# A change to a kernel

A Trainium2 kernel in Tile. Each change is traced through the code before it is run; then its result is given, and at the end why.

## The inputs

From the reference program:

~~~python
D_MODEL = 2048
BATCH = 1
SEQ = 256
DEPTH = 2
HEAD_DIM = 128
MIX_WIDTH = D_MODEL
GDN_HEADS = MIX_WIDTH // (2 * HEAD_DIM)
GDN_WIDTH = GDN_HEADS * HEAD_DIM
LRU_WIDTH = MIX_WIDTH - GDN_WIDTH
LRU_BLOCK = HEAD_DIM
LRU_BLOCKS = LRU_WIDTH // LRU_BLOCK
FOX_HEADS = MIX_WIDTH // (2 * HEAD_DIM)
FOX_WIDTH = FOX_HEADS * HEAD_DIM
MOBA_HEADS = (MIX_WIDTH - FOX_WIDTH) // HEAD_DIM
MOBA_WIDTH = MOBA_HEADS * HEAD_DIM
CONV_WIDTH = 4
GDN_CHUNK = 64
LRU_C = 8.0
FOX_Q_BLOCK = 128
MOBA_BLOCK = 256
MOBA_TOPK = 3
MOBA_Q_CHUNK = 16
ROPE_THETA = 500000.0
ROPE_DIM = HEAD_DIM // 4
D_FF = ((8 * D_MODEL + 3 * 256 - 1) // (3 * 256)) * 256
NORM_EPS = 1e-6
N_EVEN = (DEPTH + 1) // 2
N_ODD = DEPTH // 2
AB_SIZES = (GDN_WIDTH, GDN_WIDTH, GDN_WIDTH, GDN_WIDTH, GDN_HEADS, GDN_HEADS, LRU_WIDTH, LRU_WIDTH)
AB_IN = 4 * GDN_WIDTH + 2 * GDN_HEADS + 2 * LRU_WIDTH
CD_SIZES = (FOX_WIDTH, FOX_WIDTH, FOX_WIDTH, FOX_HEADS, MOBA_WIDTH, MOBA_WIDTH, MOBA_WIDTH)
~~~

The reference program's inputs, by name, type and shape:

~~~text
x: float32 [1, 256, 2048]
ab_norm: float32 [1, 2048]
ab_w_in: float32 [1, 2048, 6160]
ab_conv_qkv: float32 [1, 4, 3072]
ab_a_log: float32 [1, 8]
ab_dt_bias: float32 [1, 8]
ab_out_norm: float32 [1, 128]
ab_lru_conv_w: float32 [1, 4, 1024]
ab_lru_conv_b: float32 [1, 1024]
ab_lru_wa: float32 [1, 8, 128, 128]
ab_lru_ba: float32 [1, 1024]
ab_lru_wx: float32 [1, 8, 128, 128]
ab_lru_bx: float32 [1, 1024]
ab_lru_lambda: float32 [1, 1024]
ab_w_out: float32 [1, 2048, 2048]
cd_norm: float32 [1, 2048]
cd_w_in: float32 [1, 2048, 6152]
cd_f_bias: float32 [1, 8]
cd_w_out: float32 [1, 2048, 2048]
ffn_norm: float32 [2, 2048]
ffn_w_gate: float32 [2, 2048, 5632]
ffn_w_up: float32 [2, 2048, 5632]
ffn_w_down: float32 [2, 5632, 2048]
final_norm: float32 [2048]
~~~

## The kernel

This version passes the check below. Parts that the changes do not touch are left out, as marked.

~~~python
import concourse.bass as bass
from concourse import mybir
from concourse.mybir import dt
F32, F32R, I32 = dt.float32, dt.float32r, dt.int32
AF = mybir.ActivationFunctionType
ALU = mybir.AluOpType
AX = mybir.AxisListType
PSUM = bass.MemoryType.PSUM
D = 2048
T = 256
NK = D // 128
NH = 8
FF = 5632
NJ = FF // 128
NB = FF // 512
EPS = 1e-6
SCALE = 128 ** -0.5
_COLS = [("n0", 16), ("n1", 16), ("n2", 16), ("n3", 16), ("cq", 96), ("cl", 32), ("clb", 8),
         ("lba", 8), ("lbx", 8), ("lam", 8), ("on", 1), ("alog", 8), ("dtb", 8), ("fb", 8)]
COL, _o = {}, 0
for _n, _w in _COLS:
    COL[_n] = (_o, _o + _w)
    _o += _w
NCOL = _o
_TABS = [("ident", 128), ("e16", 16), ("e8", 8), ("ones", 128), ("vm", 128), ("u", 128), ("mz", 128), ("mneg", 128), ("mb", 128),
         ("ml", 32), ("i16", 16), ("half", 2)]
TAB, _o = {}, 0
for _n, _w in _TABS:
    TAB[_n] = (_o, _o + _w)
    _o += _w
NTAB = _o
NTAB0 = 152
HB = 8
class Phase:
    def tile(self, *a, **k):
        return self.pool.tile(*a, **k)
def body(tc, A, out):
    nc = tc.nc
    PE, S, V, G = nc.tensor, nc.scalar, nc.vector, nc.gpsimd
    from contextlib import ExitStack
    es = ExitStack()
    pool = lambda name, bufs, **kw: es.enter_context(tc.tile_pool(name=name, bufs=bufs, **kw))
    cst = pool("cst", 1)
    res = pool("res", 1)
    wr = pool("wr", 3)
    wh = pool("wh", 4)
    wl = pool("wl", 3)
    acc = pool("acc", 4, space=PSUM)
    msp = pool("msp", 4, space=PSUM)
    mx, ogp = Phase(), Phase()
    loads, more = [0], []
    def phase(mixer):
        st = ExitStack()
        sub = lambda name, bufs: st.enter_context(tc.tile_pool(name=name, bufs=bufs))
        ogp.pool = sub("og" if mixer else "hid", 3 if mixer else 1)
        mx.pool = sub("mx" if mixer else "fx", 1)
        more[:] = [] if mixer else [1]
        loads[0] = -12
        return st
    def ms(shape, name):
        return msp.tile(shape, F32, tag="ms", name=name)
    h = res.tile([128, 2, D], F32, name="h")
    X = res.tile([128, NK, 2, T], F32R, name="X", tag="X")
    tab = cst.tile([128, NTAB], F32, name="tab")
    col = cst.tile([128, NCOL], F32, name="col")
    nc.sync.dma_start(col[:, 0:16], A["col"][:, 0:16])
    wz = h[:, 0, 0:256]
    V.memset(wz, 0.0)
    S.activation(wz[:, 0:1], wz[:, 1:2], AF.Copy)
    Pz = ms([128, 256], "Pz")
    for _ in range(6):
        PE.matmul(Pz, wz[:, 128:256], wz[:, 0:256], start=True, stop=True)
    tb = {n: tab[:, a:b] for n, (a, b) in TAB.items()}
    cl = {n: col[:, a:b] for n, (a, b) in COL.items()}
    def rsqrt(y, x, tmp):
        V.tensor_scalar(out=tmp.bitcast(I32), in0=x.bitcast(I32), scalar1=1, scalar2=None, op0=ALU.logical_shift_right)
        V.tensor_scalar(out=y.bitcast(I32), in0=tmp.bitcast(I32), scalar1=-1, scalar2=0x5F3759DF,
                        op0=ALU.mult, op1=ALU.add)
        for _ in range(3):
            V.tensor_tensor(out=tmp, in0=y, in1=y, op=ALU.mult)
            V.scalar_tensor_tensor(out=tmp, in0=tmp, scalar=-0.5, in1=x, op0=ALU.mult, op1=ALU.mult)
            V.scalar_tensor_tensor(out=y, in0=tmp, scalar=1.5, in1=y, op0=ALU.add, op1=ALU.mult)
    def log1p_exp_negabs(y, x, n, name):
        u = mx.tile([128, n], F32, name=name + "_u", tag="sm", bufs=12)
        z = mx.tile([128, n], F32, name=name + "_z", tag="sm", bufs=12)
        z2 = mx.tile([128, n], F32, name=name + "_z2", tag="sm", bufs=12)
        V.scalar_tensor_tensor(out=u, in0=x, scalar=-1.0, in1=x, op0=ALU.mult, op1=ALU.min)
# ... lines 88 to 91 left out
        V.tensor_tensor(out=z, in0=z, in1=u, op=ALU.mult)
        V.tensor_tensor(out=z2, in0=z, in1=z, op=ALU.mult)
        V.tensor_scalar(out=y, in0=z2, scalar1=2.0 / 19, scalar2=2.0 / 17, op0=ALU.mult, op1=ALU.add)
# ... lines 95 to 97 left out
        V.tensor_tensor(out=y, in0=y, in1=z, op=ALU.mult)
    tasks, done = [], set()
    count = [0]
    def start(gen, pace=2):
        if next(gen, tasks) is not tasks:
            tasks.append([count[0], gen, pace])
    def step(t):
        tasks.remove(t)
        if next(t[1], tasks) is not tasks:
            tasks.append([count[0], *t[1:]])
    def run(gen):
        while True:
            try:
                next(gen)
            except StopIteration as e:
                return e.value
    def need(what):
        while what not in done:
            step(tasks[0])
    def finish():
        while tasks:
            step(tasks[0])
    def tick():
        count[0] += 1
        n = 0
        for t in list(tasks):
            if count[0] - t[0] >= t[2] and n < 2:
                step(t)
                n += 1
    def load(src):
        loads[0] += 1
        if more and loads[0] > 0 and loads[0] % 4 == 0:
            raw = mx.tile([128, 1024], F32, name="raw4", tag="raw4", bufs=1)
        else:
            raw = wr.tile([128, 1024], F32, name="raw")
        nc.sync.dma_start(raw, src)
        return raw
    def split(raw):
        hi = wh.tile([128, 1024], F32R, name="whi")
        lo = wl.tile([128, 1024], F32R, name="wlo")
        S.copy(hi, raw)
        V.tensor_sub(lo, raw, hi.bitcast(F32))
        return hi, lo
    def unit(src):
        return split(load(src))
    def wstat(src, wide=False, mid=None):
        n = 2 if wide else 1
        P = acc.tile([128, n, T], F32, name="Pw", tag="acc")
        for u in range(2):
            hi, lo = (t.rearrange("p (k n) -> p k n", n=128) for t in unit(src[u]))
            for kk in range(8):
                k = 8 * u + kk
                if wide:
                    PE.matmul(P.rearrange("p a b -> p (a b)"), hi[:, kk], X[:, k].rearrange("p a b -> p (a b)"),
                              start=k == 0, stop=False)
                else:
                    PE.matmul(P[:, 0], hi[:, kk], X[:, k, 0], start=k == 0, stop=False)
                    PE.matmul(P[:, 0], hi[:, kk], X[:, k, 1], start=False, stop=False)
                PE.matmul(P[:, 0], lo[:, kk], X[:, k, 0], start=False, stop=k == NK - 1)
            if u == 1 and mid:
                mid()
            tick()
        return P if wide else P[:, 0]
    def first(srcs, w):
        xt = ogp.tile([128, NK, T], F32, name="xt", tag="og")
        Ps = [ms([128, T], "Pw") for _ in srcs]
        for q in range(4):
            ks, c = slice(4 * q, 4 * q + 4), slice(q % 2 * 512, q % 2 * 512 + 512)
            nc.sync.dma_start(xt[:, ks], A["xt"][:, ks])
            if q % 2 == 0:
                ws = [(wr.tile([128, 1024], F32, name="raw"), wh.tile([128, 1024], F32R, name="whi"),
                       wl.tile([128, 1024], F32R, name="wlo")) for _ in srcs]
            for i, (raw, _, _) in enumerate(ws):
                nc.sync.dma_start(raw[:, c], srcs[i][q // 2][:, c])
            if q == 0:
                nc.sync.dma_start(tab[:, 0:NTAB0], A["tab"][:, 0:NTAB0])
                nc.sync.dma_start(col[:, 16:], A["col"][:, 16:])
            for k in range(4 * q, 4 * q + 4):
                S.activation(X[:, k, 0], xt[:, k], AF.Copy, scale=w[:, k:k + 1])
                V.scalar_tensor_tensor(out=X[:, k, 1], in0=xt[:, k], scalar=w[:, k:k + 1], in1=X[:, k, 0].bitcast(F32),
                                       op0=ALU.mult, op1=ALU.subtract)
            for P, (raw, hi, lo) in zip(Ps, ws):
                S.copy(hi[:, c], raw[:, c])
                V.tensor_sub(lo[:, c], raw[:, c], hi[:, c].bitcast(F32))
                hi, lo = (t.rearrange("p (k n) -> p k n", n=128) for t in (hi, lo))
                for k in range(4 * q, 4 * q + 4):
                    PE.matmul(P, hi[:, k % 8], X[:, k, 0], start=k == 0, stop=False)
                    PE.matmul(P, hi[:, k % 8], X[:, k, 1], start=False, stop=False)
                    PE.matmul(P, lo[:, k % 8], X[:, k, 0], start=False, stop=k == NK - 1)
        return Ps
    def scaled(P, name, scale=1.0, tag="t1", bufs=5):
        a = mx.tile([128, T], F32, name=name, tag=tag, bufs=bufs)
        S.copy(a, P[:, 1])
        V.tensor_tensor(out=a, in0=P[:, 0], in1=a, op=ALU.add)
        if scale == 1.0:
            V.tensor_tensor(out=a, in0=a, in1=nrm["rb"], op=ALU.mult)
        else:
            V.scalar_tensor_tensor(out=a, in0=a, scalar=scale, in1=nrm["rb"], op0=ALU.mult, op1=ALU.mult)
        return a
    def xstat(xk, srcs, tail=0):
        Ps = [acc.tile([128, 512], F32, name=f"Px{t}", tag="acc") for t in range(2)]
        n = len(srcs) * 2
        held = []
        for u, src in enumerate(srcs):
            w = [t.rearrange("p (k n) -> p k n", n=512) for t in unit(src)]
            held.append((u, w))
            if u < len(srcs) - tail:
                todo, held = [(u, w, (0, 1))], []
            elif u < len(srcs) - 1:
                continue
            else:
                todo = [(*x, (t,)) for t in range(2) for x in held]
            for u1, (hi, lo), tt in todo:
                for kk in range(2):
                    k = 2 * u1 + kk
                    x = xk(k)
                    for t in tt:
                        ts = slice(t * 128, (t + 1) * 128)
                        PE.matmul(Ps[t], x[:, 0, ts], hi[:, kk], start=k == 0, stop=False)
                        PE.matmul(Ps[t], x[:, 0, ts], lo[:, kk], start=False, stop=False)
                        PE.matmul(Ps[t], x[:, 1, ts], hi[:, kk], start=False, stop=k == n - 1)
            tick()
        return Ps
    ssp = res.tile([128, 2, 4], F32, name="ssp")
    nrm = {}
    def sumsq(g, *ts):
        for t in ts or range(2):
            j = mx.tile([128, 512], F32, name="junk", tag="t2", bufs=4)
            S.activation(j, h[:, t, g * 512:(g + 1) * 512], AF.Square, accum_out=ssp[:, t, g:g + 1])
    def to_x(g, w, late=False):
        if late:
            yield
        for kt in range(4 * g, 4 * g + 4):
            P = ms([128, T], "Pt")
            for t in range(2):
                PE.transpose(P[:, t * 128:(t + 1) * 128], h[:, t, kt * 128:(kt + 1) * 128], tb["ident"])
            S.activation(X[:, kt, 0], P, AF.Copy, scale=w[:, kt:kt + 1])
            V.scalar_tensor_tensor(out=X[:, kt, 1], in0=P, scalar=w[:, kt:kt + 1], in1=X[:, kt, 0].bitcast(F32),
                                   op0=ALU.mult, op1=ALU.subtract)
    def rstd():
        x = mx.tile([128, 2], F32, name="rx", tag="sm", bufs=12)
        tmp = mx.tile([128, 2], F32, name="rt", tag="sm", bufs=12)
        rs = res.tile([128, 2], F32, name="rs", tag="rs", bufs=2)
        V.tensor_reduce(out=x, in_=ssp, axis=AX.X, op=ALU.add)
        V.tensor_scalar(out=x, in0=x, scalar1=1.0 / D, scalar2=EPS, op0=ALU.mult, op1=ALU.add)
        rsqrt(rs, x, tmp)
        nrm["rs"] = rs
    def rstd_rows():
        rs = nrm["rs"]
        dg = mx.tile([128, 2, 128], F32, name="dg", tag="t1", bufs=5)
        P = ms([128, 2, 128], "Prb")
        for t in range(2):
            V.tensor_scalar_mul(dg[:, t], tb["ident"], rs[:, t:t + 1])
            PE.matmul(P[:, t], tb["ones"], dg[:, t], start=True, stop=True)
        rb = res.tile([128, T], F32, name="rb", tag="rb", bufs=1)
        S.copy(rb, P.rearrange("p a b -> p (a b)"))
        nrm["rb"] = rb
    def out_proj(xk, srcs4, then=None, tail=0):
        for g in range(4):
            Ps = xstat(xk, srcs4(g), tail if g == 3 else 0)
            for t in range(2):
                hs = h[:, t, g * 512:(g + 1) * 512]
                V.tensor_tensor(out=hs, in0=Ps[t], in1=hs, op=ALU.add)
            if then:
                then(g)
    def norm_then(w):
        def f(g):
            sumsq(g)
            start(to_x(g, w, late=True))
            if g == 3:
                finish()
        return f
    def total(a, b, name):
        t = mx.tile([128, 1024], F32, name=name, tag="T", bufs=3)
        V.tensor_tensor(out=t, in0=a, in1=b, op=ALU.add)
        hi = mx.tile([128, 1024], F32R, name="thi", tag="thi", bufs=2)
        lo = mx.tile([128, 1024], F32R, name="tlo", tag="tlo", bufs=2)
        S.copy(hi, t)
        V.tensor_sub(lo, t, hi.bitcast(F32))
        return t, (hi, lo)
    def combine(x4):
        f = mx.tile([128, 4, T], F32, name="cf", tag="cf", bufs=1)
        c = mx.tile([128, 4, 2, 128], F32, name="cc4", tag="cc4", bufs=1)
        r = mx.tile([128, 2, 4, 2, 128], F32R, name="comb", tag="comb", bufs=2)
        V.tensor_tensor(out=f, in0=x4[:, :, 0].bitcast(F32), in1=x4[:, :, 1].bitcast(F32), op=ALU.add)
        a11, a21, a12, a22 = (f[:, 2 * j:2 * j + 2, t * 128:(t + 1) * 128] for j in range(2) for t in range(2))
        for i, (x, y) in enumerate(((a21, a22), (a21, a11), (a22, c[:, 1]), (a12, c[:, 2]))):
            V.tensor_tensor(out=c[:, i], in0=x, in1=y, op=ALU.subtract)
        S.copy(r[:, 0], c)
        V.tensor_tensor(out=r[:, 1], in0=c, in1=r[:, 0].bitcast(F32), op=ALU.subtract)
        return r
    class Bank:
        def __init__(self, t, n):
            self.t, self.n, self.i = t, n, 0
        def add(self, A, B):
            hi, lo = (t.rearrange("p (k n) -> p k n", n=512) for t in B)
            for kk in range(2):
                xh, xl = A(kk)
                PE.matmul(self.t, xh, hi[:, kk], start=self.i == kk == 0, stop=False)
                PE.matmul(self.t, xh, lo[:, kk], start=False, stop=False)
                PE.matmul(self.t, xl, hi[:, kk], start=False, stop=kk == 1 and self.i == self.n - 1)
            self.i += 1
    def block(src, x, comb, nd, hooks, tail=0, lead=2):
        plain = [(i, u) for m in range(nd) if m not in comb for u in (2 * m, 2 * m + 1) for i in range(2)]
        n, ns = len(plain) // 2, len(comb)
        F = [[Bank(acc.tile([128, 512], F32, name=f"F{t}{i}", tag="acc"), n + (ns if t * i == 0 else 0)) for i in range(2)]
             for t in range(2)]
        M = [Bank(ms([128, 512], f"M{j}"), ns) for j in range(4)]
        def xs(k, t):
            return [x(k)[:, j, t * 128:(t + 1) * 128] for j in range(2)]
        def seven(m):
            c = comb[m]()
            cx = lambda i: lambda kk: [c[:, j, i, kk] for j in range(2)]
            q = lambda j, t: lambda kk: xs(4 * m + 2 * j + kk, t)
            b11 = load(src(0, 2 * m))
            M[0].add(q(0, 0), split(b11))
            yield
            b12 = load(src(1, 2 * m))
            t, w = total(b11, b12, "T1")
            M[1].add(cx(0), w)
            yield
            b22 = load(src(1, 2 * m + 1))
            F[0][1].add(cx(3), split(b22))
            yield
# ... lines 322 to 325 left out
            yield
            b21 = load(src(0, 2 * m + 1))
            F[0][0].add(q(1, 0), split(b21))
            yield
            F[1][0].add(q(1, 1), total(t, b21, "T4")[1])
            yield
        def ends():
            c1, v, w5, w7 = (mx.tile([128, 512], F32, name=f"e{i}", tag=f"e{i}", bufs=1) for i in range(4))
            S.copy(c1, M[0].t)
            for o, a, b, op in ((v, M[2], c1, ALU.subtract), (w5, M[1], v, ALU.add), (v, M[3], v, ALU.add), (w7, M[3], w5, ALU.add)):
                V.tensor_tensor(out=o, in0=a.t, in1=b, op=op)
            return [[c1, w5], [v, w7]]
        sevens = [s for m in comb for s in [seven(m)] for _ in range(7)]
        trail = 3 if nd > 3 else 2
        gaps = max(len(plain) - lead - trail, 1)
        held, e, k = [], None, 0
        for j, (i, u) in enumerate(plain):
            if j in hooks:
                hooks[j]()
            w = unit(src(i, u))
            held.append((i, u, w))
            if j < len(plain) - tail:
                todo, held = [(*held[0], (0, 1))], []
            elif j < len(plain) - 1:
                continue
            else:
                todo = [(*y, (t,)) for t in range(2) for y in held]
            for i1, u1, w1, tt in todo:
                for t in tt:
                    F[t][i1].add(lambda kk: xs(2 * u1 + kk, t), w1)
            tick()
            while k < len(sevens) and k < (j - lead + 2) * len(sevens) // gaps:
                next(sevens[k])
                k += 1
                if k == len(sevens):
                    e = ends()
        return [[y.t for y in f] for f in F], e
    def ffn(L, then, fin=None):
        gu, dn = A[f"gu{L}"], A[f"dn{L}"]
        todo, cx, ch = [], {}, {}
        def turn():
            hid, j, t, a = todo.pop(0)
            P = ms([128, 4, 128], "Ph")
            for i in range(4):
                PE.transpose(P[:, i], a[:, i * 128:(i + 1) * 128], tb["ident"])
            d = hid[:, 4 * j:4 * j + 4, :, t * 128:(t + 1) * 128]
            S.copy(d[:, :, 0], P)
            V.tensor_tensor(out=d[:, :, 1], in0=P, in1=d[:, :, 0].bitcast(F32), op=ALU.subtract)
        b = 0
        for piece in (4, 4, 3):
            hid = ogp.tile([128, 16, 2, T], F32R, name="hid", tag="hid")
            for j in range(piece):
                hooks = {2: turn, 3: turn} if todo else {}
                if b == 0:
                    hooks[4] = lambda: cx.update({0: combine(X[:, 0:4])})
                    hooks[8] = rstd
                if j == 1:
                    hooks[5] = lambda: ch.update({0: combine(hid[:, 0:4])})
                F, e = block(lambda i, u: gu[b, u, i], lambda k: X[:, k], {0: lambda: cx[0]}, 4, hooks, lead=2 if b else 5)
                a = [mx.tile([128, 512], F32, name=f"fa{t}", tag="fa", bufs=4) for t in range(2)]
                for t in range(2):
# ... lines 387 to 412 left out
    def small_proj(src, n):
        raw = mx.tile([128, NK, n], F32, name="sraw", tag="t1", bufs=5)
        nc.sync.dma_start(raw, src)
        w = mx.tile([128, NK, 2, n], F32R, name="sw2", tag="t2", bufs=4)
        S.copy(w[:, :, 0], raw)
        V.tensor_sub(w[:, :, 1], raw, w[:, :, 0].bitcast(F32))
        P = ms([2 * n, 2 * T], "Ps")
# ... lines 420 to 422 left out
        sp = mx.tile([2 * n, 2, T], F32, name="sp", tag="t2", bufs=4)
        S.copy(sp.rearrange("p a b -> p (a b)"), P)
        yield
        Q = ms([128, 2, n], "Psq")
# ... lines 427 to 430 left out
        o = mx.tile([128, 2, n], F32, name="so", tag="so", bufs=1)
# ... lines 432 to 434 left out
    def conv(P, w, bias=None):
        x = mx.tile([128, T], F32, name="cx", tag="cx", bufs=2)
        if len(P.shape) == 3:
            S.copy(x, P[:, 1])
            V.tensor_tensor(out=x, in0=P[:, 0], in1=x, op=ALU.add)
            P = x
        V.tensor_tensor(out=x, in0=P, in1=nrm["rb"], op=ALU.mult)
        c = mx.tile([128, T], F32, name="cv", tag="cv", bufs=4)
# ... lines 443 to 450 left out
    def mixer0():
        W = A["w0w"]
        beta = mx.tile([128, 2, NH], F32, name="beta")
        gg = mx.tile([128, 2, NH], F32, name="gg")
        eG = mx.tile([128, 2, 2, NH], F32, name="eG")
        neG = mx.tile([128, NH], F32, name="neG")
        def gates():
            yield
            ba = yield from small_proj(A["w0s"], 16)
            S.activation(beta, ba[:, :, 0:NH], AF.Sigmoid)
            ea = mx.tile([128, NH], F32, name="ea")
            S.activation(ea, cl["alog"], AF.Exp)
            xa = mx.tile([128, 2, NH], F32, name="xa", tag="sm", bufs=12)
            for t in range(2):
                V.tensor_tensor(out=xa[:, t], in0=ba[:, t, NH:], in1=cl["dtb"], op=ALU.add)
            xaf, ggf = (t.rearrange("p a b -> p (a b)") for t in (xa, gg))
            yield from log1p_exp_negabs(ggf, xaf, 16, "sp")
            V.scalar_tensor_tensor(out=ggf, in0=xaf, scalar=0.0, in1=ggf, op0=ALU.max, op1=ALU.add)
            for t in range(2):
                V.scalar_tensor_tensor(out=gg[:, t], in0=gg[:, t], scalar=-1.0, in1=ea, op0=ALU.mult, op1=ALU.mult)
            for _ in range(3):
                yield
            Pc = ms([128, 2, 16], "Pcum")
            PE.matmul(Pc[:, 0], tb["u"], ggf, start=True, stop=True)
            PE.matmul(Pc[:, 1], tb["vm"], ggf, start=True, stop=True)
            S.activation(eG.rearrange("p a b c -> p a (b c)"), Pc, AF.Exp)
            V.tensor_scalar_mul(neG, eG[:, 0, 1], -1.0)
            done.add("gates")
        c8 = mx.tile([128, 8], F32, name="c8")
        def lru_rate():
            nl = mx.tile([128, 16], F32, name="nl", tag="nl", bufs=1)[:, 0:8]
            V.tensor_scalar_mul(nl, cl["lam"], -1.0)
            yield from log1p_exp_negabs(c8, nl, 8, "sl")
            V.scalar_tensor_tensor(out=c8, in0=nl, scalar=0.0, in1=c8, op0=ALU.max, op1=ALU.add)
            V.tensor_scalar_mul(c8, c8, 8.0)
            done.add("rate")
        lsc = []
        HS = mx.tile([128, 8, T], F32, name="HS", tag="hs", bufs=1)
        def lru_tile(n, P, lw):
            R, XI = lsc[0][:, 0], lsc[0][:, 1]
            xc = conv(P, cl["cl"][:, 4 * n:4 * n + 4], cl["clb"][:, n:n + 1])
            yield
            Pg = ms([128, 2, T], "Pgate")
            PE.matmul(Pg[:, 0], lw[:, 0], xc, start=True, stop=True)
            PE.matmul(Pg[:, 1], lw[:, 1], xc, start=True, stop=True)
            S.activation(R[:, n], Pg[:, 0], AF.Sigmoid, bias=cl["lba"][:, n:n + 1])
            S.activation(XI[:, n], Pg[:, 1], AF.Sigmoid, bias=cl["lbx"][:, n:n + 1])
            S.activation(R[:, n], R[:, n], AF.Copy, scale=c8[:, n:n + 1])
            V.tensor_tensor(out=XI[:, n], in0=XI[:, n], in1=xc, op=ALU.mult)
            done.add(f"lru{n}")
        def lru_scan():
# ... lines 502 to 504 left out
            R, XI = lsc[0][:, 0], lsc[0][:, 1]
# ... lines 506 to 512 left out
            for n in range(0, 10, 2):
                if n < 8:
                    a2 = mx.tile([128, 2, T], F32, name="a2", tag="t2", bufs=4)
# ... lines 516 to 533 left out
        def head_conv(hd, i, P, dst):
            c = conv(P, cl["cq"][:, 4 * (8 * i + hd):4 * (8 * i + hd) + 4])
            if dst is None:
                S.activation(c, c, AF.Silu)
                return c
            for ch in range(2):
                S.activation(dst[ch], c[:, ch * 128:(ch + 1) * 128], AF.Silu)
        def pair_task(pr):
# ... lines 542 to 545 left out
            x, tmp, r = (mx.tile([128, 2, 2, 2], F32, name=f"ss{i}", tag="sm", bufs=12) for i in range(3))
            decs = []
            for j, hd in enumerate(hds):
                qk = qks[hd]
                sq = mx.tile([128, 2, 2, 128], F32, name="sq", tag="t2", bufs=4)
                vg = mx.tile([128, 2, 128], F32, name="vg", tag="t1", bufs=5)
# ... lines 552 to 562 left out
                dec = mx.tile([128, 2, 128], F32, name="dec", tag="t1", bufs=5)
# ... lines 564 to 568 left out
            if h0 == 0:
                cols[gr] = mx.tile([128, 4, 2, 4], F32, name="cc", tag="cc", bufs=2)
# ... lines 571 to 576 left out
            for hh, (hd, dec) in enumerate(zip(hds, decs), h0):
# ... lines 578 to 581 left out
                vt = mx.tile([128, 2, 128], F32, name="vt", tag="vt", bufs=HB)
                kt = mx.tile([128, 128], F32, name="kt", tag="kt", bufs=HB)
# ... lines 584 to 591 left out
                if hh == 0:
                    mats[gr] = ogp.tile([128, 4, 8, 128], F32, name="gsc", tag="og")
# ... lines 594 to 606 left out
        def group_task(gr):
# ... lines 608 to 612 left out
            Xi = mx.tile([128, 8, 32], F32, name="Xi", tag="xi", bufs=1)
            Vc = mx.tile([128, 8, 32], F32, name="Vc", tag="t1", bufs=5)
            L = mx.tile([128, 8, 16], F32, name="L16", tag="l16", bufs=3)
            Xs = mx.tile([128, 8, 16], F32, name="X16", tag="l16", bufs=3)
            tmp = mx.tile([128, 8, 16], F32, name="tmp16", tag="l16", bufs=3)
            def to_px():
                for q in range(4):
                    s = slice(32 * q, 32 * q + 32)
                    V.transpose(out=Px[s, :, s], in_=Xi[s])
# ... lines 622 to 628 left out
            for l in range(1, 15):
# ... lines 630 to 633 left out
                V.tensor_tensor(out=Xs[:, :, 0:n], in0=Xs[:, :, 0:n], in1=tmp[:, :, 0:n], op=ALU.subtract)
                if l % 2 == 0 and l < 14:
                    yield
            for i in range(2):
                V.tensor_scalar_mul(Xi[:, :, 16 * i:16 * i + 16], Xs, tb["half"][:, i:i + 1])
            to_px()
            yield
            yield
            quarters = [slice(32 * i, 32 * i + 32) for i in range(4)]
            P1 = ms([128, 8, 32], "Pi1")
            for m in range(8):
                for s in quarters:
                    PE.matmul(P1[s, m], Cb[s, m, s], Xi[s, m], start=True, stop=True)
            V1 = mx.tile([128, 8, 32], F32, name="V1", tag="t1", bufs=5)
# ... lines 648 to 657 left out
            V1 = mx.tile([128, 8, 32], F32, name="V3", tag="t1", bufs=5)
            pairs = [(slice(b0, b0 + 32), slice(b0 + 32, b0 + 64)) for b0 in (0, 64)]
            for a, b in pairs:
                for m in range(8):
# ... lines 662 to 669 left out
            for a, b in pairs:
                V.tensor_scalar_mul(Px[a, :, b], P2[a], -1.0)
            Sst, outs = None, []
            cc = cols[gr]
            for ch in range(2):
                z = [heads[hd][1][:, ch] for hd in hds]
                yield
                if ch == 1:
                    zt = mx.tile([128, 4, 128], F32, name="zv", tag="t2", bufs=4)
                    Pks = ms([128, 4, 128], "Pks")
                    for hh, hd in enumerate(hds):
                        PE.matmul(Pks[:, hh], heads[hd][0][:, 0], Sst[:, hh], start=True, stop=True)
                    for hh, hd in enumerate(hds):
                        V.scalar_tensor_tensor(out=zt[:, hh], in0=Pks[:, hh], scalar=neG[:, hd:hd + 1],
                                               in1=z[hh], op0=ALU.mult, op1=ALU.add)
# ... lines 685 to 689 left out
                y = mx.tile([128, 4, 128], F32, name="y", tag="t2", bufs=4)
# ... lines 691 to 693 left out
                c1 = mx.tile([128, 4, 128], F32, name="c1", tag="t2", bufs=4)
# ... lines 695 to 703 left out
                if ch == 0:
                    PS = ms([128, 4, 128], "PS")
                    for hh, hd in enumerate(hds):
                        PE.matmul(PS[:, hh], heads[hd][2], y[:, hh], start=True, stop=True)
                    Sst = mx.tile([128, 4, 128], F32, name="Sst", tag="Sst", bufs=1)
# ... lines 709 to 712 left out
                o = mx.tile([128, 4, 128], F32, name="orw", tag="orw", bufs=2)
                S.copy(o, Po)
                if ch == 1:
                    yield
                    Pq = ms([128, 4, 128], "Pq")
                    for hh, hd in enumerate(hds):
                        PE.matmul(Pq[:, hh], heads[hd][0][:, 1], Sst[:, hh], start=True, stop=True)
                    for hh, hd in enumerate(hds):
                        V.scalar_tensor_tensor(out=o[:, hh], in0=Pq[:, hh], scalar=eG[:, 0, 1, hd:hd + 1], in1=o[:, hh],
                                               op0=ALU.mult, op1=ALU.add)
                outs.append(o)
            while gr not in zs:
                yield
            so = mx.tile([128, 2, 4], F32, name="sso", tag="sm", bufs=12)
            for ch, o in enumerate(outs):
                for hh in range(4):
                    j = mx.tile([128, 128], F32, name="junk2", tag="t2", bufs=4)
                    S.activation(j, o[:, hh], AF.Square, accum_out=so[:, ch, hh:hh + 1])
            yield
            r2 = mx.tile([128, 2, 4], F32, name="rq4b", tag="sm", bufs=12)
            r3 = mx.tile([128, 2, 4], F32, name="rq4c", tag="sm", bufs=12)
            V.tensor_tensor(out=so, in0=so, in1=cc[:, 0], op=ALU.mult)
            V.tensor_tensor(out=so, in0=so, in1=cc[:, 0], op=ALU.mult)
            V.tensor_scalar(out=so, in0=so, scalar1=1.0 / 128, scalar2=EPS, op0=ALU.mult, op1=ALU.add)
            rsqrt(r2, so, r3)
            V.tensor_tensor(out=r2, in0=r2, in1=cc[:, 0], op=ALU.mult)
            yield
            for ch, o in enumerate(outs):
                for hh, hd in enumerate(hds):
                    V.scalar_tensor_tensor(out=o[:, hh], in0=o[:, hh], scalar=r2[:, ch, hh:hh + 1],
                                           in1=zs[gr][:, ch, hh * 128:(hh + 1) * 128], op0=ALU.mult, op1=ALU.mult)
            if gr == 0:
                mats["O"] = ogp.tile([128, 8, 2, T], F32R, name="Od", tag="og")
            yield
            for ch, o in enumerate(outs):
                PT = ms([128, 4, 128], "PT")
                for hh in range(4):
                    PE.transpose(PT[:, hh], o[:, hh], tb["ident"])
                d = mats["O"][:, 4 * gr:4 * gr + 4, :, ch * 128:(ch + 1) * 128]
                S.activation(d[:, :, 0], PT, AF.Copy, scale=cl["on"][:, 0:1])
                V.scalar_tensor_tensor(out=d[:, :, 1], in0=PT, scalar=cl["on"][:, 0:1], in1=d[:, :, 0].bitcast(F32),
                                       op0=ALU.mult, op1=ALU.subtract)
            done.add(f"group{gr}")
        def zproj(zg):
            Ps = xstat(lambda k: X[:, k], [A["w0x"][zg, u] for u in range(8)])
            if zg == 1:
                need("group0")
            zsil = mx.tile([128, 2, 512], F32, name="zsil", tag="zs", bufs=1)
            for t in range(2):
                S.activation(zsil[:, t], Ps[t], AF.Silu, scale=nrm["rs"][:, t:t + 1])
            zs[zg] = zsil
        waiting, qks, vals = [], {}, {}
        def convs(n):
            for hd, which, P in [waiting.pop(0) for _ in waiting[:n]]:
                if hd not in qks:
                    qks[hd] = [mx.tile([128, 2, 128], F32, name=f"qk{ch}", tag=f"qk{ch}", bufs=(4, HB)[ch]) for ch in range(2)]
                c = head_conv(hd, (1, 0, 2)[which], P, [q[:, which] for q in qks[hd]] if which < 2 else None)
                if which == 2:
                    vals[hd] = c
                elif which == hd % 2 == 1:
                    start(pair_task(hd // 2))
        def ready():
            rstd_rows()
            start(gates())
        order = [(2 * p + i, which) for p in range(4) for i, which in ((0, 0), (0, 1), (1, 0), (1, 1), (0, 2), (1, 2))]
        tile_of = lambda hd, which: W[16 + 3 * hd + which]
        waiting += [(*o, P) for o, P in zip(order, first([tile_of(*o) for o in order[:3]], cl["n0"]))]
        for n, o in enumerate(order[3:]):
            waiting.append((*o, wstat(tile_of(*o), True, mid=ready if n == 1 else None)))
            if n == 0:
                for g in range(4):
                    nc.sync.dma_start(h[:, :, g * 512:(g + 1) * 512], A["x"][:, :, g * 512:(g + 1) * 512])
                    sumsq(g)
                nc.sync.dma_start(tab[:, NTAB0:], A["tab"][:, NTAB0:])
                rstd()
                start(lru_rate())
                continue
            convs(2)
            if o == (NH - 1, 2):
                convs(8)
            if o[1] == 2 and o[0] % 4 == 3:
                start(group_task(o[0] // 4))
        lsc.append(ogp.tile([128, 2, 8, T], F32, name="lsc", tag="og"))
        for n in range(8):
            lw = mx.tile([128, 2, 128], F32, name="lw", tag="t1", bufs=5)
            nc.sync.dma_start(lw, A["lruw"][n])
            start(lru_tile(n, wstat(W[n], True), lw))
        start(lru_scan(), 1)
        zproj(0)
        zproj(1)
        Ol = ogp.tile([128, 8, 2, T], F32R, name="Ol", tag="og")
        for n in range(8):
            u = scaled(wstat(W[8 + n], True), "ly", tag="cv", bufs=4)
            S.activation(u, u, AF.Gelu_apprx_tanh)
            need(f"hs{n}")
# ... lines 808 to 810 left out
        wo = A["wo0"]
        out_proj(lambda k: Ol[:, k], lambda g: [wo[g, 4 + u] for u in range(4)])
        finish()
        Od = mats["O"]
        out_proj(lambda k: Od[:, k], lambda g: [wo[g, u] for u in range(4)], norm_then(cl["n1"]))
    def mixer1():
        W = A["w1w"]
        lf = mx.tile([128, 2, NH], F32, name="lf")
        nf = mx.tile([8, 2, T], F32R, name="nf", tag="Sst", bufs=1)
        def forget():
            ff = yield from small_proj(A["w1s"], 8)
            xf = mx.tile([128, 2, NH], F32, name="xf", tag="nl", bufs=1)
            for t in range(2):
                V.tensor_tensor(out=xf[:, t], in0=ff[:, t], in1=cl["fb"], op=ALU.add)
            xff, lff = (t.rearrange("p a b -> p (a b)") for t in (xf, lf))
            yield from log1p_exp_negabs(lff, xff, 16, "ls")
            V.scalar_tensor_tensor(out=lff, in0=xff, scalar=0.0, in1=lff, op0=ALU.min, op1=ALU.subtract)
            yield
            Pf = ms([8, 2, 128], "Pf")
            PE.matmul(Pf[:, 0], lf[:, 0], tb["u"], start=True, stop=True)
            PE.matmul(Pf[:, 1], lf[:, 0], tb["ones"], start=True, stop=False)
            PE.matmul(Pf[:, 1], lf[:, 1], tb["u"], start=False, stop=True)
            S.activation(nf[:, 0], Pf.rearrange("p a b -> p (a b)"), AF.Copy, scale=-1.0)
            V.scalar_tensor_tensor(out=nf[:, 1], in0=Pf.rearrange("p a b -> p (a b)"), scalar=-1.0,
                                   in1=nf[:, 0].bitcast(F32), op0=ALU.mult, op1=ALU.subtract)
            done.add("forget")
        rope = mx.tile([32, 2, T], F32, name="rope", tag="zs", bufs=1)
        nc.sync.dma_start(rope, A["rope"])
        vv = ogp.tile([128, 2, 2, 1024], F32, name="vv", tag="og")
        Of = ogp.tile([128, 8, 2, T], F32R, name="Of", tag="og")
        Om = ogp.tile([128, 8, 2, T], F32R, name="Om", tag="og")
        def values(i):
            for g in range(2):
                Ps = xstat(lambda k: X[:, k], [A["w1x"][2 * i + g, u] for u in range(8)])
                if i == g == 0:
                    rstd()
                    start(forget())
                for t in range(2):
                    V.tensor_scalar_mul(vv[:, i, t, g * 512:(g + 1) * 512], Ps[t], nrm["rs"][:, t:t + 1])
        def attend(i, hd, q, k, O):
            if i == 0:
                sel = mx.tile([8, 128], F32R, name="sel", tag="kt", bufs=HB)
                S.copy(sel, tb["ident"][0:8, hd:hd + 1].to_broadcast([8, 128]))
            yield
            sc = ms([128, 3, 128], "Psc")
            wide = sc[:, 1:3].rearrange("p a b -> p (a b)")
            for dst, qs, ks in ((sc[:, 0], slice(0, 128), slice(0, 128)), (wide, slice(128, 256), slice(0, 256))):
                PE.matmul(dst, q[:, qs], k[:, ks], start=True, stop=i == 1)
                if i == 0:
                    PE.matmul(dst, sel, nf[:, 0, ks], start=False, stop=False)
                    PE.matmul(dst, sel, nf[:, 1, ks], start=False, stop=True)
            p = mx.tile([128, 3, 128], F32, name="pr", tag="t2", bufs=4)
            m = mx.tile([128, 2], F32, name="mxx", tag="sm", bufs=12)
            s = mx.tile([128, 2], F32, name="sxx", tag="sm", bufs=12)
            blocks = (p[:, 0], p[:, 1:3].rearrange("p a b -> p (a b)"))
            V.tensor_tensor(out=p[:, 0], in0=sc[:, 0], in1=tb["mneg"], op=ALU.add)
            V.tensor_tensor(out=blocks[1], in0=wide, in1=tab[:, TAB["mz"][0]:TAB["mneg"][1]], op=ALU.add)
            for b in range(2):
                V.tensor_reduce(out=m[:, b:b + 1], in_=blocks[b], axis=AX.X, op=ALU.max)
            V.tensor_scalar_mul(m, m, -1.0)
            for b in range(2):
# ... lines 872 to 876 left out
            PT = ms([128, 3, 128], "PpT")
            for b in range(3):
                PE.transpose(PT[:, b], p[:, b], tb["ident"])
            pt = mx.tile([128, 3, 128], F32, name="pt", tag="t2", bufs=4)
            S.copy(pt, PT)
            yield
            Po = ms([128, T], "PoT")
            vs = slice(hd * 128, (hd + 1) * 128)
            PE.matmul(Po, vv[:, i, 0, vs], pt[:, 0:2].rearrange("p a b -> p (a b)"), start=True, stop=False)
            PE.matmul(Po[:, 128:256], vv[:, i, 1, vs], pt[:, 2], start=False, stop=True)
            S.copy(O[:, hd, 0], Po)
            V.tensor_tensor(out=O[:, hd, 1], in0=Po, in1=O[:, hd, 0].bitcast(F32), op=ALU.subtract)
        rot = [(r + 16) % 32 for r in range(32)]
        def qk_head(i, hd):
            r = []
            for which in range(2):
                t = scaled(wstat(W[16 * i + 2 * hd + which], True), "qkt", SCALE if which == 0 else 1.0, "vt", HB)
                if i == 1:
                    sw = mx.tile([32, T], F32, name="sw", tag="t1", bufs=5)
                    V.stream_shuffle(sw, t[0:32], rot)
                    V.tensor_tensor(out=sw, in0=sw, in1=rope[:, 1], op=ALU.mult)
                    V.tensor_tensor(out=t[0:32], in0=t[0:32], in1=rope[:, 0], op=ALU.mult)
                    V.tensor_tensor(out=t[0:32], in0=t[0:32], in1=sw, op=ALU.add)
                r.append(t)
            return r
        for i, O in ((0, Of), (1, Om)):
            values(i)
# ... lines 904 to 909 left out
        wo = A["wo1"]
        out_proj(lambda k: Of[:, k], lambda g: [wo[g, u] for u in range(4)])
        finish()
        out_proj(lambda k: Om[:, k], lambda g: [wo[g, 4 + u] for u in range(4)], norm_then(cl["n3"]))
    with phase(True):
        mixer0()
    with phase(False):
        ffn(0, norm_then(cl["n2"]))
    with phase(True):
        mixer1()
    cs = [slice(i * 512, (i + 1) * 512) for i in range(4)]
    fo = []
    def first_half(g):
        if g == 0:
            fo.append(res.tile([128, 3, D], F32, name="fin", tag="X"))
            nc.sync.dma_start(fo[0][:, 2], A["fw"].to_broadcast([128, D]))
        sumsq(g)
        for t in range(2):
            V.tensor_tensor(out=fo[0][:, t, cs[g]], in0=h[:, t, cs[g]], in1=fo[0][:, 2, cs[g]], op=ALU.mult)
        if g == 1:
            V.tensor_reduce(out=part, in_=ssp[:, :, 0:2], axis=AX.X, op=ALU.add)
            V.tensor_scalar(out=part, in0=part, scalar1=1.0 / D, scalar2=EPS, op0=ALU.mult, op1=ALU.add)
            S.activation(pre, part, AF.Sqrt)
    def second_half(t):
        o = fo[0][:, t]
        for g in (2, 3):
            sumsq(g, t)
            V.tensor_tensor(out=o[:, cs[g]], in0=h[:, t, cs[g]], in1=fo[0][:, 2, cs[g]], op=ALU.mult)
        x, y, z = (f[:, t:t + 1] for f in (xf, yf, zf))
        V.scalar_tensor_tensor(out=z, in0=ssp[:, t, 2:3], scalar=1.0 / D, in1=part[:, t:t + 1], op0=ALU.mult, op1=ALU.add)
        V.scalar_tensor_tensor(out=x, in0=ssp[:, t, 3:4], scalar=1.0 / D, in1=z, op0=ALU.mult, op1=ALU.add)
        S.activation(y, x, AF.Sqrt)
        V.reciprocal(y, y)
        V.tensor_tensor(out=z, in0=y, in1=y, op=ALU.mult)
        V.scalar_tensor_tensor(out=z, in0=z, scalar=-0.5, in1=x, op0=ALU.mult, op1=ALU.mult)
        V.scalar_tensor_tensor(out=y, in0=z, scalar=1.5, in1=y, op0=ALU.add, op1=ALU.mult)
# ... lines 946 to 951 left out
    part, pre, xf, yf, zf = (res.tile([128, 2], F32, name=f"fin{i}") for i in range(5))
# ... lines 953 to 955 left out
def layout(inputs):
    import numpy as np
    I = {k: np.asarray(v) for k, v in inputs.items()}
    f = np.float32
    ca = np.ascontiguousarray
    def wtiles(w, cols):
        return ca(np.stack([w[:, c:c + 128].reshape(-1, 128, 128).reshape(2, 8, 128, 128).transpose(0, 2, 1, 3).reshape(2, 128, -1)
                            for c in cols]))
    def xgroups(w, cols):
        return ca(np.stack([w[:, c:c + 512].reshape(-1, 2, 128, 512).transpose(0, 2, 1, 3).reshape(-1, 128, 1024)
                            for c in cols]))
# ... lines 967 to 1017 left out
def kernel(**inputs):
# ... lines 1019 to 1024 left out
    A = {n: nc.dram_tensor(f"in_{n}", a.shape, dt.from_np(a.dtype), kind="ExternalInput").ap() for n, a in arrays.items()}
    out = nc.dram_tensor("out_h", (128, 2, D), F32, kind="ExternalOutput").ap()
# ... lines 1027 to 1031 left out
~~~

## The check

Each version is built for the chip and then run in the instruction-level simulator with its race detector on. The run must end, and the outputs must be finite and agree with the reference within bounds. A version can fail by a data race, a semaphore race, a deadlock, NaN or inf, wrong values, a read of memory that it has not written, or a refusal by the build. The simulator fills memory that was never written with NaN and refuses most reads of bytes that still belong to an earlier tile. Tile gives a tile its slot at its first write; tiles of one tag take their slots in the order in which the code first writes them, while other ready work may be reordered; a deadlock over slots is found when the kernel is built.

## Change 1, to the kernel above

~~~diff
--- before.py
+++ after.py
@@ -29,7 +29,7 @@
     TAB[_n] = (_o, _o + _w)
     _o += _w
 NTAB = _o
-NTAB0 = 152
+NTAB0 = 280
 HB = 8
 class Phase:
     def tile(self, *a, **k):
@@ -68,7 +68,7 @@
     V.memset(wz, 0.0)
     S.activation(wz[:, 0:1], wz[:, 1:2], AF.Copy)
     Pz = ms([128, 256], "Pz")
-    for _ in range(6):
+    for _ in range(5):
         PE.matmul(Pz, wz[:, 128:256], wz[:, 0:256], start=True, stop=True)
     tb = {n: tab[:, a:b] for n, (a, b) in TAB.items()}
     cl = {n: col[:, a:b] for n, (a, b) in COL.items()}
@@ -140,9 +140,9 @@
         return hi, lo
     def unit(src):
         return split(load(src))
-    def wstat(src, wide=False, mid=None):
+    def wstat(src, wide=False, mid=None, spare=False):
         n = 2 if wide else 1
-        P = acc.tile([128, n, T], F32, name="Pw", tag="acc")
+        P = ms([128, n, T], "Pw") if spare else acc.tile([128, n, T], F32, name="Pw", tag="acc")
         for u in range(2):
             hi, lo = (t.rearrange("p (k n) -> p k n", n=128) for t in unit(src[u]))
             for kk in range(8):
@@ -160,31 +160,53 @@
         return P if wide else P[:, 0]
     def first(srcs, w):
         xt = ogp.tile([128, NK, T], F32, name="xt", tag="og")
-        Ps = [ms([128, T], "Pw") for _ in srcs]
-        for q in range(4):
-            ks, c = slice(4 * q, 4 * q + 4), slice(q % 2 * 512, q % 2 * 512 + 512)
+        rawb = ogp.tile([128, 4, 1024], F32, name="rawb", tag="og")
+        lob = ogp.tile([128, 4, 1024], F32R, name="lob", tag="og")
+        Ps = [acc.tile([128, T], F32, name="Pw", tag="acc") for _ in srcs]
+        for k0, k1 in ((0, 2), (2, 4), (4, 8), (8, 12), (12, 16)):
+            v, ks, c = k0 // 8, slice(k0, k1), slice(k0 % 8 * 128, k0 % 8 * 128 + (k1 - k0) * 128)
             nc.sync.dma_start(xt[:, ks], A["xt"][:, ks])
-            if q % 2 == 0:
-                ws = [(wr.tile([128, 1024], F32, name="raw"), wh.tile([128, 1024], F32R, name="whi"),
-                       wl.tile([128, 1024], F32R, name="wlo")) for _ in srcs]
-            for i, (raw, _, _) in enumerate(ws):
-                nc.sync.dma_start(raw[:, c], srcs[i][q // 2][:, c])
-            if q == 0:
+            if k0 == 0:
+                raws = [wr.tile([128, 1024], F32, name="raw") for _ in range(3)] + [h[:, 1, 0:1024]]
+            elif k0 == 8:
+                raws = [rawb[:, i] for i in range(4)]
+            if k0 % 8 == 0:
+                his = [wh.tile([128, 1024], F32R, name="whi") for _ in srcs]
+                los = [wl.tile([128, 1024], F32R, name="wlo") for _ in range(3)] + [lob[:, v]]
+            for raw, src in zip(raws, srcs):
+                nc.sync.dma_start(raw[:, c], src[v][:, c])
+            if k0 == 2:
                 nc.sync.dma_start(tab[:, 0:NTAB0], A["tab"][:, 0:NTAB0])
                 nc.sync.dma_start(col[:, 16:], A["col"][:, 16:])
-            for k in range(4 * q, 4 * q + 4):
+            for k in range(k0, k1):
                 S.activation(X[:, k, 0], xt[:, k], AF.Copy, scale=w[:, k:k + 1])
                 V.scalar_tensor_tensor(out=X[:, k, 1], in0=xt[:, k], scalar=w[:, k:k + 1], in1=X[:, k, 0].bitcast(F32),
                                        op0=ALU.mult, op1=ALU.subtract)
-            for P, (raw, hi, lo) in zip(Ps, ws):
+            for P, raw, hi, lo in zip(Ps, raws, his, los):
                 S.copy(hi[:, c], raw[:, c])
                 V.tensor_sub(lo[:, c], raw[:, c], hi[:, c].bitcast(F32))
                 hi, lo = (t.rearrange("p (k n) -> p k n", n=128) for t in (hi, lo))
-                for k in range(4 * q, 4 * q + 4):
+                for k in range(k0, k1):
                     PE.matmul(P, hi[:, k % 8], X[:, k, 0], start=k == 0, stop=False)
                     PE.matmul(P, hi[:, k % 8], X[:, k, 1], start=False, stop=False)
                     PE.matmul(P, lo[:, k % 8], X[:, k, 0], start=False, stop=k == NK - 1)
-        return Ps
+            if k0 % 4 == 0 and k1 > 2:
+                S.activation(xt[:, ks], xt[:, ks], AF.Square)
+            elif k0 == 2:
+                S.activation(xt[:, 0:4], xt[:, 0:4], AF.Square)
+        return Ps, xt
+    def squares(sq):
+        add = lambda a, b: V.tensor_tensor(out=sq[:, a], in0=sq[:, a], in1=sq[:, b], op=ALU.add)
+        add(slice(0, 4), slice(4, 8))
+        add(slice(8, 12), slice(12, 16))
+        yield
+        for a, n in ((8, 4), (2, 2), (1, 1)):
+            add(slice(0, n), slice(a, a + n))
+        yield
+        P = ms([128, 2], "Prs")
+        for t in range(2):
+            PE.matmul(P[:, t:t + 1], sq[:, 0, t * 128:(t + 1) * 128], tb["ones"][:, 0:1], start=True, stop=True)
+        rstd(P)
     def scaled(P, name, scale=1.0, tag="t1", bufs=5):
         a = mx.tile([128, T], F32, name=name, tag=tag, bufs=bufs)
         S.copy(a, P[:, 1])
@@ -234,12 +256,14 @@
             S.activation(X[:, kt, 0], P, AF.Copy, scale=w[:, kt:kt + 1])
             V.scalar_tensor_tensor(out=X[:, kt, 1], in0=P, scalar=w[:, kt:kt + 1], in1=X[:, kt, 0].bitcast(F32),
                                    op0=ALU.mult, op1=ALU.subtract)
-    def rstd():
+    def rstd(P=None):
         x = mx.tile([128, 2], F32, name="rx", tag="sm", bufs=12)
         tmp = mx.tile([128, 2], F32, name="rt", tag="sm", bufs=12)
         rs = res.tile([128, 2], F32, name="rs", tag="rs", bufs=2)
-        V.tensor_reduce(out=x, in_=ssp, axis=AX.X, op=ALU.add)
-        V.tensor_scalar(out=x, in0=x, scalar1=1.0 / D, scalar2=EPS, op0=ALU.mult, op1=ALU.add)
+        if P is None:
+            V.tensor_reduce(out=x, in_=ssp, axis=AX.X, op=ALU.add)
+            P = x
+        V.tensor_scalar(out=x, in0=P, scalar1=1.0 / D, scalar2=EPS, op0=ALU.mult, op1=ALU.add)
         rsqrt(rs, x, tmp)
         nrm["rs"] = rs
     def rstd_rows():
@@ -776,17 +800,17 @@
             start(gates())
         order = [(2 * p + i, which) for p in range(4) for i, which in ((0, 0), (0, 1), (1, 0), (1, 1), (0, 2), (1, 2))]
         tile_of = lambda hd, which: W[16 + 3 * hd + which]
-        waiting += [(*o, P) for o, P in zip(order, first([tile_of(*o) for o in order[:3]], cl["n0"]))]
-        for n, o in enumerate(order[3:]):
-            waiting.append((*o, wstat(tile_of(*o), True, mid=ready if n == 1 else None)))
+        Ps, sq = first([tile_of(*o) for o in order[:4]], cl["n0"])
+        waiting += [(*o, P) for o, P in zip(order, Ps)]
+        start(squares(sq), 1)
+        for n, o in enumerate(order[4:]):
+            waiting.append((*o, wstat(tile_of(*o), True, mid=ready if n == 1 else None, spare=n < 3)))
             if n == 0:
-                for g in range(4):
-                    nc.sync.dma_start(h[:, :, g * 512:(g + 1) * 512], A["x"][:, :, g * 512:(g + 1) * 512])
-                    sumsq(g)
                 nc.sync.dma_start(tab[:, NTAB0:], A["tab"][:, NTAB0:])
-                rstd()
                 start(lru_rate())
                 continue
+            if n >= 8 and n < 12:
+                nc.sync.dma_start(h[:, :, (n - 8) * 512:(n - 7) * 512], A["x"][:, :, (n - 8) * 512:(n - 7) * 512])
             convs(2)
             if o == (NH - 1, 2):
                 convs(8)
~~~

### Trace

1. The hunks in order.
 - `NTAB0` goes from 152 to 280, which splits the two `tab` loads elsewhere.
 - The warm-up matmuls into `Pz` drop from 6 to 5.
 - `wstat` gains `spare`, which takes its bank from `msp` (tag "ms") instead of `acc`.
 - `first` now takes four weight sources. It adds `rawb` and `lob` in tag "og", moves `Ps` to `acc`, uses `h[:, 1, 0:1024]` as a fourth raw buffer, cuts the work into five pieces, and squares `xt` in place.
 - `squares` is new: adds over `xt`, then two matmuls into a "ms" bank `Prs`.
 - `rstd` takes an optional PSUM input.
 - In `mixer0`, `order[4:]` replaces `order[3:]`, the `x` loads into `h` move to n = 8..11, and the `sumsq` and `rstd` calls at n = 0 go.

2. Table split. ident 128 + e16 16 + e8 8 = 152, and ones runs 152..280, so `tab[:, 0:280]` now brings in exactly `ones`. The rest comes from `tab[:, NTAB0:]` at n = 0. Is `tb["ones"]` loaded before `squares` reads it? The load is issued in `first` at `k0 == 2`, ahead of the matmul, and the tile dependency orders them. Closed. Dropping one warm-up leaves `Pz` unread in any case.

3. Slices in `first`.
 - (0,2): v 0, c 0..256. (2,4): v 0, c 256..512. (4,8): v 0, c 512..1024.
 - (8,12): v 1, c 0..512. (12,16): v 1, c 512..1024.

 `hi[:, k % 8]` over each k range lies inside the c just written: k = 2,3 read columns 256..512, and k = 12..15 read 512..1024. `start=k == 0` occurs only in the first piece and `stop` at k = 15. `raws` has 3+1 entries, then 4; `his` has 4; `los` has 3+1. The zips are all of length 4. The accumulation of four interleaved groups, each with its own `start=k == 0`, needs four banks, since the Trainium skill's PSUM page says a second `first_mm` in one bank clears the first group's bits; four `acc` tiles are four padded banks. Closed.

4. Slots of `wr`, `wh`, `wl`. `wr` has 3 and takes 3 once; later `load` calls follow. `wh` has 4 and takes 4 at v = 0, then 4 at v = 1, whose first writes at k0 = 8 wait for the v = 0 matmuls, all of which precede them and need nothing from v = 1. `wl` has 3 and takes 3 and 3 likewise. No cycle.

5. Tag "og" has 3 slots in the mixer phase. First writes: `xt`, then `lob` (index 0 at k0 = 0), then `rawb` at k0 = 8. Three slots, three tiles. Each is 16 KiB a partition: xt 16·256·4, rawb 4·1024·4, lob the same, equal to `gsc` at 4·8·128·4. So there is no growth. The next tile is `gsc`. `lob` and `rawb` have their last reads inside `first`, and `xt` in the `squares` matmuls, none of which depends on `gsc`. Closed.

6. `h[:, 1, 0:1024]` as raw. Does it meet `wz = h[:, 0, 0:256]`? Index 1 against index 0: disjoint. It is written by DMA per c, and read by `S.copy(hi[:, c], raw[:, c])` and `tensor_sub` of the same c. The later `x` loads overwrite it, and the tile framework orders write after read. With 20 loop trips (24 − 4), n reaches 8, 9, 10, 11, giving columns 0, 512, 1024 and 1536: all of `h`. The `continue` applies only at n = 0. The first printed later use of `h` is `out_proj`. Closed.

7. Squares of `xt`. Piece (0,2): `k1 > 2` false and k0 is not 2, so nothing. (2,4): 2 % 4 is not 0, so the `elif` squares 0:4. (4,8), (8,12), (12,16): each squares its own range. Every k exactly once, after the two reads into `X` in that or an earlier piece. Later DMAs into `xt` touch other k. Closed.

8. The fold. 0:4 += 4:8 and 8:12 += 12:16; then n=4,a=8: 0:4 += 8:12; n=2,a=2: 0:2 += 2:4; n=1,a=1: 0 += 1. The total of 16 is in `sq[:, 0]`. The matmul has `lhsT` = 128 features × 128 tokens and `rhs` = ones column, giving tokens × 1. `rs[p, t]` is then token 128t+p, which is the layout of `h[:, t]`. `rstd_rows` uses the same `ones` as a full broadcasting matrix. The second `start=True` in one bank clears bits, not data, and column 0 no longer accumulates. VectorE reading `Prs` takes one PSUM tensor input, which is legal. Both matmul operands are F32.

9. Does `nrm["rs"]` exist when `ready` runs? `start(squares, 1)` runs the first part at count 0. Trip n = 0: the tick at u = 0 (count 1) steps the second part, and the tick at u = 1 (count 2) steps the third, calling `rstd(P)`. `ready` runs as `mid` in n = 1, u = 1. So `rs` is set before. `ssp` is no longer written here, and its next read is after `norm_then` has written all g and t. Closed.

10. The waiting queue. Four from `first`; n = 0 makes 5; n = 1 makes 6, then `convs(2)` leaves 4; n = 2: 5 to 3; n = 3: 4 to 2; n = 4: 3 to 1; n = 5: 2 to 0; then one in, one out. `acc` is next wanted at n = 3, by when `convs` has named all four first banks for reading. `conv` handles 2-D and 3-D: a spare tile is [128, 2, 256], exactly one 2 KiB bank, and is returned whole because `wide` is True.

11. Can tag "ms" (4 slots) jam? First-write order: `Pz`, Pw(n=0), `Prs`, Pw(n=1), `Prb`, Pw(n=2), then the banks of `gates`. Four slots hold the first four; `Prb` takes the slot freed by `Pz` or `Prs`; Pw(n=2) takes the other. Three spares then stay until n = 3 and n = 4, with one slot for the transient banks. Reading Pw(n=0) needs `rb` at most through the "cx" slots of the earlier convs, hence `Prb` and `Prs`, both written earlier and released by their own single read. In `gates`, `Ps` is copied to `sp` before `Psq`.

12. `pair_task(0)` starts after n = 2's `convs`, at count 6, and may step at count 8, while the three spares are held. Its PSUM lines are left out. What would free the spares is `conv` on them, which uses "cx", "cv" and `rb`. As far as printed, `conv` waits on nothing from `pair_task`, and ready work may move ahead of a slot wait. No cycle follows from the printed lines.

13. Weighing. No fault was found in order, slots, coverage or arithmetic. The riskiest new access is the set of three spare banks held in tag "ms" beside `Prs`, `Prb` and the side tasks; it is closed by `S.copy(x, P[:, 1])` and `V.tensor_tensor(out=x, in0=P[:, 0], in1=x, op=ALU.add)` in `conv`, which depend only on banks written before. The remaining doubt is the unprinted part of `pair_task`. The forecast is that the version passes.

Verdict before the run: it passes the check (chance of passing: 85 in 100).

### Result

The version passed the check. It also gave the right result on a Trainium2 chip.

## Why change 1 passed

A near version read memory that it had not written, or went out of bounds:

~~~text
RuntimeError: Attempt to read data for sbuf tensor tab_78 (id: 8) accessed memory that's uninitialized
~~~

From that version to this one:

~~~diff
--- before.py
+++ after.py
@@ -30,5 +30,5 @@
     _o += _w
 NTAB = _o
-NTAB0 = 152
+NTAB0 = 280
 HB = 8
 class Phase:
~~~

The easiest place to break was the new early reader of the `ones` columns. `squares` is started with pace 1, so its third part, `PE.matmul(P[:, t:t + 1], sq[:, 0, t * 128:(t + 1) * 128], tb["ones"][:, 0:1], start=True, stop=True)`, is written at the second `tick()` of the n = 0 `wstat`. The load `nc.sync.dma_start(tab[:, NTAB0:], A["tab"][:, NTAB0:])` comes only after that `wstat` returns.

By `_TABS`, `ones` is columns 152 to 279 (128 + 16 + 8 = 152). With `NTAB0 = 280` the load inside `first`, at `k0 == 2`, already covers them.

The near version differs only in `NTAB0 = 152`. Its first load ends just before column 152, so the matmul reads it before the code writes it. The message names tensor `tab` and uninitialized memory, but not the instruction; in the printed code this matmul is the only reader of `tab` columns from 152 on that is written before the second load.

The kernel before the change was safe with 152, because its first `ones` reader, `rstd_rows`, ran from `mid` at n = 1, after the second load.

The deciding rule comes from the code and the message: the read must follow the write in the written order. The near version on a chip: not run.

The trace in hindsight. The forecast was right. Step 2 decided it: it placed `ones` at 152..280 and its load in `first` ahead of the matmul. Step 9 supplied the timing, counts 1 and 2, that makes the wider first load necessary. Step 13 named the three spare banks as riskiest; the near run shows the table split was a live risk too. Steps 10 to 12 rested partly on left-out lines of `conv`, `pair_task` and `small_proj`. The clean build settles the slot doubt over tag "ms", and the chip run supports the fold and the in-place squares.

To carry over. When a change moves a reader of a constant table earlier, compute the columns it reads and check that a load covering them is written before that reader, counting the task steps by hand where the reader sits in a generator.
